# A change to a kernel

A Trainium2 kernel in raw Bass. Each change is traced through the code before it is run; then its result is given, and at the end why.

## The inputs

From the reference program:

~~~python
D_MODEL = 1024
BATCH = 1
SEQ = 256
DEPTH = 2
MIX_WIDTH = D_MODEL
SSD_HEADS = 8
SSD_HEAD_DIM = 64
SSD_INNER = SSD_HEADS * SSD_HEAD_DIM
SSD_GROUPS = 2
SSD_STATE = 128
SSD_CONV = 4
SSD_CHUNK = 256
SSD_XBC = SSD_INNER + 2 * SSD_GROUPS * SSD_STATE
SC_HEADS = 4
SC_HEAD_DIM = 64
SC_WIDTH = SC_HEADS * SC_HEAD_DIM
SC_CONV = 3
NSA_HEADS = 4
NSA_HEAD_DIM = 64
NSA_WIDTH = NSA_HEADS * NSA_HEAD_DIM
NSA_KV = NSA_HEAD_DIM
CMP_BLOCK = 32
CMP_STRIDE = 16
CMP_HIDDEN = 128
SEL_BLOCK = 64
SEL_TOPK = 16
SEL_LOCAL = 2
WINDOW = 512
Q_BLOCK = 128
ROPE_THETA = 10000.0
D_FF = 2752
FFN_CONV = 3
EPS = 1e-6
NEG = -1e30
FORCE = 1e9
IN_SIZES = (SSD_INNER, SSD_XBC, SSD_HEADS, SC_WIDTH, SC_WIDTH, SC_WIDTH, NSA_WIDTH,
            NSA_KV, NSA_KV, NSA_KV, NSA_KV, NSA_KV, NSA_KV, 3 * NSA_HEADS)
N_IN = sum(IN_SIZES)
GRID_W = 64
CTX_LEN = 256
N_MIXERS = 4
N_MOD = 9
D_FF_2 = 2816
ROPE_BASE = 10000.0
ROPE_DIM = 64
NEG_INF = -1e30
MLA_HEADS = 8
MLA_Q_RANK = 512
MLA_NOPE = 128
def setup_inputs(seed=0):
    out = dict(first_inputs(seed))
    for name, value in second_inputs(seed + 1).items():
        if name != "x":
            out[name + "_2"] = value
    return out
def setup_inputs(seed=0):
    import zlib
    import numpy as np
    out = dict(_drawn_inputs(seed))
    spreads = {}
    factors = {'ssd_d': 5.875,
     'ssd_norm_w': 3.509,
     'cmp_k_pos': 8.0,
     'cmp_v_pos': 8.0,
     'ffn_norm_w': 3.17,
     'ffn_conv_b': 3.16,
     'final_norm_w': 2.776,
     'mod_b_2': 2.872,
     'norm_g_2': 8.0,
     'final_norm_g_2': 2.802,
     'mla_q_norm_2': 8.0,
     'mla_kv_norm_2': 8.0,
     'swa_sink_2': 8.0}
    for name, (base, spread) in spreads.items():
        noise = np.random.default_rng([zlib.crc32(name.encode()), seed]).standard_normal(out[name].shape)
        drawn = base * np.exp(spread * noise) if base else spread * noise
        out[name] = jnp.asarray(drawn.astype(out[name].dtype))
    for name, factor in factors.items():
        out[name] = (out[name] * factor).astype(out[name].dtype)
    return out
~~~

## The kernel

This version passes the check below. Parts that the changes do not touch are left out, as marked.

~~~python
from contextlib import ExitStack
import concourse.bass as bass
import numpy as np
from concourse import mybir
F32 = mybir.dt.float32
F32R = mybir.dt.float32r
ALU = mybir.AluOpType
ACT = mybir.ActivationFunctionType
AXX = mybir.AxisListType.X
P = 128
DM = 1024
KD = DM // P
T = 256
EPS = 1e-6
NEG = -1e30
LAYERS = 2
# ... lines 17 to 20 left out
FF1, FF1_TILES = 2752, 22
FF1_UP = [f"l{_l}_up" for _l in range(LAYERS)]
CMP_BLOCK, CMP_STRIDE, N_CMP = 32, 16, 15
# ... lines 24 to 30 left out
RAW = 4
HALVES = 2
PANEL = 2048
HALF_FF = 11
DOWN = HALF_FF * P
RAW_W = T + 2
# ... lines 37 to 50 left out
IN_ORDER = (0, 1, 3, 7, 8, 9, 10, 11, 12, 5, 6, 4)
# ... lines 52 to 60 left out
SPLIT_AT = {}
# ... lines 62 to 67 left out
        SPLIT_AT[_at] = len(SPLIT_AT)
# ... lines 69 to 96 left out
ORDER, RAW_AT = [], {}
# ... lines 98 to 102 left out
    RAW_AT[_name, _n] = _k
# ... lines 104 to 109 left out
    out, at = {}, 0
# ... lines 111 to 126 left out
        self.at = {}
    def take(self, name, n):
        base = self.at.get(name, 0)
        self.at[name] = base + n
        return base
class Chain:
    def __init__(self, eng, sem):
        self.eng, self.sem, self.n = eng, sem, 0
    def __call__(self, ins):
        self.n += 1
        ins.then_inc(self.sem, 1)
        self.eng.wait_ge(self.sem, self.n)
def raw_slot(name, n):
    return RAW_AT[name, n] % RAW
def landed_value(name, n):
    return RAW_AT[name, n] // RAW * 16 + 16
# ... lines 143 to 145 left out
def ff1_pair(name, n):
    return name in FF1_UP and n == FF1_TILES - 1
def landed_part(name, n, x):
    first, blocks = half_used(name, n)
    if blocks:
        return x[:, 0:PANEL].rearrange("p (t k c) -> p t k c", t=2, k=KD)[:, :, :, 0:64]
    return x[:, 0:KD * P if first else panel_width(name, n)]
def split_part(name, n, x):
    first, blocks = half_used(name, n)
    at = KD * P if (name, n) == raws_of(name, 1)[-1] and name.endswith("_in") else 0
# ... lines 156 to 161 stand in the diff
def k_half(x, i):
    return x[:, 0:PANEL].rearrange("p (t k c) -> p t k c", t=2, k=KD)[:, :, i * (KD // 2):(i + 1) * (KD // 2), :]
def pair_tile_of(name, m):
    return name == "m1b_down" and m < KD - 1
def half_slot(name, n):
    return SPLIT_AT[name, n] % HALVES
def two_blocks(nc, xT, ctxT, params_d, consts_d, weights, out_d):
    ctx = ExitStack()
    with ctx:
        bytes_at = [nc.sbuf_base + 31 & ~31]
        def sb(name, shape, dt=F32, at=None):
            off = bytes_at[0] if at is None else at
            size = 4 * int(np.prod(shape[1:])) + 31 & ~31
            if at is None:
                bytes_at[0] += size
            assert off + size <= nc.sbuf_usable_end, name
            return nc.alloc_sbuf_tensor_at("sb_" + name, shape, dt, offset=off)
        sems = {}
        def S(name):
            if name not in sems:
                sems[name] = ctx.enter_context(nc.semaphore(name))
            return sems[name]
        raw = [sb(f"raw{s}", [P, PANEL]) for s in range(RAW)]
        w_hi = [sb(f"w_hi{s}", [P, PANEL], F32R) for s in range(HALVES)]
        w_lo = [sb(f"w_lo{s}", [P, PANEL], F32R) for s in range(HALVES)]
        res = sb("res", [P, KD, 2 * T])
        H = bytes_at[0]
# ... lines 189 to 194 stand in the diff
        turns = sb("turns", [P, 2, T], at=H + 20480)
        tpos = sb("tpos", [P, CMP_BLOCK * N_CMP + 20], at=H + 23552)
        tpos_of = tpos[:, 0:CMP_BLOCK * N_CMP].rearrange("p (c i n) -> p c i n", c=2, i=CMP_BLOCK // 2)
        kvr = sb("kvr", [P, T], at=H + 25600)
        kvv = sb("kvv", [P, T], at=H + 28672)
        sct = sb("sct", [P, 2, T], at=H + 26624)
# ... lines 201 to 218 left out
        rstd = sb("rstd", [P, 2 * T])
        rstd_of, rstd_squared = rstd[:, T:2 * T], sq_sum[:, T:2 * T]
        inv = {n: sb(f"inv{n}", [P, P]) for n in (1024, 512, 256)}
        A = bytes_at[0]
# ... lines 223 to 228 left out
        decays = [sb(f"decays{i}", [P, 2, 384], at=H + at) for i, at in enumerate((16384, 29696))]
# ... lines 230 to 233 left out
        prod = sb("prod", [P, 2 * T], at=A + 4096)
        ucv = sb("ucv", [P, 2, 2, 2 + T], at=A + 6144)
        products = sb("products", [P, DM], at=A + 6144)
# ... lines 237 to 243 stand in the diff
        hid_parts = sb("hid_parts", [P, P])
        pick = sb("pick", [P, 2, N_CMP])
        stat = sb("stat", [P, 2, 32])
# ... lines 247 to 253 left out
        bank = [ctx.enter_context(nc.psum_tensor(f"bank{b}", [P, 512], F32)) for b in range(8)]
# ... lines 255 to 265 left out
        U, at = region(0, U_TILES, UW)
        xc, at = region(at, 8, T)
        xdt, at = region(at, 2, INNER)
        yss = U[:, 0:4, PAD:UW]
        nsa_y = U[:, 4:6, PAD:UW]
        krq, at = region(at, 4, T)
        tm, at = region(at, 2, TM)
        acsT, at = region(at, T)
        nPCT, at = region(at, 2, P)
        lat_hi = sb("lat_hi", [P, 6, 512], F32R, at=M)
        lat_lo = [sb(f"lat_lo{i}", [P, 3, 512], F32R, at=H + 16384 * i + 10240) for i in range(2)]
        key_rope, at = region(6 * 512, 512)
# ... lines 278 to 288 left out
        sq_q, at = region(KD * 2 * T, 8, T)
        sq_qrot, at = region(at, 8, T)
        sq_k, at = region(at, SWA_KV, 512)
        sq_v, at = region(at, 4, T)
# ... lines 293 to 297 left out
            return pair_bank(p, 6) if p else bank[5]
        def lat_unit(u):
            p, b = u // 4, u % 4
# ... lines 301 to 310 stand in the diff
            q = (l * N_MOD + c) * KD + k
            return modT[:, q, s:s + 1]
        def ctx_scaled(k):
# ... lines 314 to 340 left out
        def _(sp):
            for q in (0, 2, 3):
                sp.dma_start(res[:, 2 * q:2 * q + 2, 0:T], xT[:, 2 * q:2 * q + 2, :]).then_inc(S(f"x_in{q}"), 16)
            sp.sem_inc(S("raw_free"), RAW)
            for k, (name, n, width) in enumerate(ORDER):
# ... lines 346 to 351 left out
                sp.wait_ge(S("raw_free"), k + 1)
                slot = raw_slot(name, n)
# ... lines 354 to 357 left out
                if begin:
                    sp.dma_start(raw[slot][:, 0:begin], src[:, 0:begin]).then_inc(S("front_landed"), 16)
                sp.dma_start(raw[slot][:, begin:width], src[:, begin:width]).then_inc(S(f"landed{slot}"), 16)
# ... lines 361 to 365 left out
        def _(pool):
# ... lines 367 to 375 left out
                    nc.gpsimd.tensor_tensor(cc, cc, U[:, U_SCH + t, PAD:UW], ALU.mult).then_inc(S("short_prod"), 1)
            def mixed_lows(l):
                for k, src, highs in ((6, nsa_y[:, 0, :], 1), (4, sct[:, 0, :], 3)):
# ... lines 379 to 387 stand in the diff
                    nc.gpsimd.tensor_tensor(sq_sum[:, a:b], sq[:, k % 2, a:b], sq_sum[:, a:b],
                                            ALU.add).then_inc(S("sq_added"), 1)
                    added += 1
# ... lines 391 to 395 left out
        def _(pe):
# ... lines 397 to 400 left out
            def mm3(out, w, x, start, stop):
                (wh, wl), (xh, xl) = w, x
                mm(out, wh, xh, start, False)
                mm(out, wh, xl, False, False)
                return mm(out, wl, xh, False, stop)
            def mm_beside(out, w, pair, start, stop):
                wh, wl = w
                mm(out, wh, pair, start, False)
# ... lines 409 to 416 stand in the diff
                if k < KD // 2:
                    pe.wait_ge(S("entry_low"), ENTERED[name, n])
                else:
                    return panel(name, n)
                slot = half_slot(name, n)
                return w_hi[slot], w_lo[slot]
            def whole(name, n):
                slot = raw_slot(name, n)
                pe.wait_ge(S(f"landed{slot}"), landed_value(name, n))
                return raw[slot]
            def both(pair, *index):
                return tuple(x[index] for x in pair)
            def cols(w, a, n=P):
                return both(w, slice(None), slice(a, a + n))
# ... lines 431 to 533 left out
            def project_by_stream(name, ready):
# ... lines 535 to 537 left out
                for n in range(KD // 2):
                    w = panel(name, n)
                    for s, at in ((0, slice(0, T)), (1, slice(T, 2 * T))) if n == KD // 2 - 1 else ((0, slice(0, 2 * T)),):
                        for t in range(2):
# ... lines 542 to 554 left out
                            if n < KD // 2 - 1:
                                last.then_inc(S("panels_used" if t else "half_panel"), 1)
                            else:
                                last.then_inc(S("panels_used" if s and t else "part_done"), 1)
                return sums
            def down_by_stream(name, mid_base):
# ... lines 561 to 566 left out
                for m in range(KD):
# ... lines 568 to 574 left out
                    last.then_inc(S("panels_used" if m < KD - 2 else "part_done"), 1)
                for m in (KD - 2, KD - 1):
# ... lines 577 to 582 left out
                    last.then_inc(S("panels_used"), 1)
                return sums
            def project(name, N, ready):
                b = take("res_done", KD)
                h = h_of(N)
                for n in range(KD // 2):
                    w = panel(name, n)
                    for t in range(2):
# ... lines 591 to 598 left out
                        last.then_inc(S("panels_used" if t else "half_panel"), 1)
            def down(name, N, mid_base):
# ... lines 601 to 604 left out
                for n in range(KD * per):
# ... lines 606 to 609 left out
                    for k in range(HALF_FF):
# ... lines 611 to 615 left out
                        else:
                            last = mm3(bank[4 + m % 2][:, 0:N], cols(w, k * P), both(f, slice(None), at), *edges)
                    last.then_inc(S("panels_used"), 1)
            def up(name, count, N, sem, ready=None, first=0):
                b = take(sem, count)
                h = h_of(N)
                for n in range(first, count):
# ... lines 623 to 625 left out
                    for half in range(2):
                        o = bank[2 * (n % 2) + half][:, 0:N]
                        for k in range(KD):
                            if ready and n == half == 0:
                                ready(k)
                            last = mm3(o, cols(w, (half * KD + k) * P), both(h, slice(None), k), k == 0, k == KD - 1)
                    last.then_inc(S("panels_used"), 1)
                return b
            def ffn1_raw(l):
# ... lines 635 to 643 stand in the diff
                        pe.wait_ge(S("up_evac"), b + n - 1)
                    if n == 0:
# ... lines 646 to 658 stand in the diff
                b = take("ff_mid", FF2_TILES)
                def step(n, w, half, k):
                    return mm3(bank[2 * (n % 2) + half][:, 0:RAW_W], cols(w, (half * KD + k) * P),
                               [x[:, :] for x in raw_of(k, True)],
                               k == 0, k == KD - 1)
                for n in range(FF2_TILES):
                    w = panel(name + "_up", n)
                    if n >= 2:
                        pe.wait_ge(S("ff_mid"), b + n - 1)
                    if n == 0:
                        pe.wait_ge(S("shift_split"), 1)
                        for half in range(2):
                            for k in range(KD - 1):
                                ready(k)
                                step(n, w, half, k)
# ... lines 674 to 679 left out
                    last.then_inc(S("panels_used"), 1)
# ... lines 681 to 687 left out
            def mixers(l):
                L = f"l{l}"
# ... lines 690 to 694 left out
                if l:
                    pe.wait_ge(S("high"), SPLIT_AT[L + "_in", 0] + 1)
                for k in range(KD):
                    if l == 0 and k < KD - 2:
                        pe.wait_ge(S("front_high"), k // 2 + 1)
                    elif l == 0:
                        pe.wait_ge(S("high"), 1)
# ... lines 702 to 714 left out
                last.then_inc(S("panels_used"), 1)
                slot = half_slot(L + "_in", IN_ORDER[1])
                pe.wait_ge(S("high"), SPLIT_AT[L + "_in", IN_ORDER[1]] + 1)
# ... lines 718 to 732 left out
                last.then_inc(S("panels_used"), 1)
# ... lines 734 to 1053 left out
            def lat_flips(u):
                W = lat_unit(u)[3]
# ... lines 1056 to 1216 left out
        def _(act):
            take = Tally().take
            def run(out, in_, func, **kw):
                return nc.scalar.activation(out, in_, func, **kw)
            def panel_done(name, n):
                act.wait_ge(S("panels_used"), SPLIT_AT[name, n] + 1)
            def high(name, n):
# ... lines 1224 to 1230 left out
            def entry_high(name, n, i):
                slot = raw_slot(name, n)
# ... lines 1233 to 1287 left out
            def res_square(N, layers=False):
# ... lines 1289 to 1292 left out
                def tile(k):
# ... lines 1294 to 1296 left out
                    if layers:
                        run(h_thin[0][:, k, :], res[:, k, 0:T], ACT.Identity,
                            scale=par("attn_norm1", k, k + 1)).then_inc(S("norm_high"), 1)
# ... lines 1300 to 1367 left out
            def first_input():
                slot, s = raw_slot("l0_in", 0), half_slot("l0_in", 0)
                for i in range(4):
                    if i == 0:
                        act.wait_ge(S("front_landed"), 16)
                    if i == 2:
                        first_squared((KD - 2, KD - 1))
                        act.wait_ge(S(f"landed{slot}"), landed_value("l0_in", 0))
                    at = slice(*FRONT[i])
                    run(w_hi[s][:, at], raw[slot][:, at], ACT.Copy).then_inc(S("front_high" if i < 3 else "high"), 1)
# ... lines 1378 to 1385 left out
            def project_raw(name, after, gain, shifted=False):
# ... lines 1387 to 1389 left out
                def tile(k):
                    act.wait_ge(S("res_done"), b + k + 1)
                    run(raw_of(k, shifted)[0][:, 0:T], res[:, k, 0:T], ACT.Identity, scale=gain(k)).then_inc(S("norm_high"), 1)
# ... lines 1393 to 1398 left out
                high(after, 1)
# ... lines 1400 to 1408 left out
            def ffn1(l, after):
                name = f"l{l}"
                u = take("up_evac", FF1_TILES)
                p = take("product_ready", FF1_TILES)
                g = take("gate_ready", FF1_TILES)
                fh = hidden(f_hi, T)
# ... lines 1415 to 1420 stand in the diff
                    if k > 2:
                        act.wait_ge(S("sq_added"), ctx_adds + k - 2)
                    out = sq_sum if k == 0 else sq[:, k % 2, :]
# ... lines 1424 to 1427 left out
                def mid_high(n):
                    act.wait_ge(S("product_ready"), p + n + 1)
                    run(fh[:, n, :], prod[:, n % 2 * T:(n % 2 + 1) * T], ACT.Copy).then_inc(S("mid_high"), 1)
                def tile(n, ahead):
# ... lines 1432 to 1435 left out
                    act.wait_ge(S("up_evac"), u + n + 1)
                    pair = ff1_pair(name + "_up", n)
                    if pair:
                        act.wait_ge(S("pair_taps"), l + 1)
                    for half in range(1 if pair else 2):
# ... lines 1441 to 1446 stand in the diff
                        ctx_square(n - 12)
                sweep(name + "_up", FF1_TILES, tile, name + "_down")
                high(name + "_down", 2)
                gated(FF1_TILES - 1)
                mid_high(FF1_TILES - 1)
# ... lines 1452 to 1455 left out
            def down_to_streams(name, after):
# ... lines 1457 to 1461 left out
                def tile(k):
# ... lines 1463 to 1467 left out
                    run(out[:, T:2 * T], res[:, k, 0:T], ACT.Square, scale=par("final1", k, k + 1)).then_inc(S("norm_sq"), 1)
                def body(n, ahead):
                    if n == 0:
                        act.wait_ge(S("norm_sum"), c + 1)
                        run(rstd[:, T:2 * T], bank[7][:, T:2 * T], ACT.Sqrt, bias=eps[:, :]).then_inc(S("rms_done"), 1)
# ... lines 1473 to 1483 left out
                run(rstd[:, 0:T], bank[7][:, T:2 * T], ACT.Identity, bias=eps_squared[:, :]).then_inc(S("first_copy"), 1)
                act.wait_ge(S("first_mix"), 1)
                run(rstd[:, 0:T], rstd[:, 0:T], ACT.Sqrt).then_inc(S("rms_done"), 1)
                run(rstd[:, T:2 * T], bank[7][:, 0:T], ACT.Sqrt, bias=eps[:, :]).then_inc(S("rms_done"), 1)
# ... lines 1488 to 1511 left out
                sweep(name + "_up", FF2_TILES, tile, name + "_down")
# ... lines 1513 to 1522 left out
            def mixers(l):
                L = f"l{l}"
# ... lines 1525 to 1561 left out
                def conditions(first, end):
                    for i in range(first, end if l == 0 else first):
                        if i >= 8 and i % 4 == 0:
                            act.wait_ge(S("cond_spread"), i // 4 - 1)
                        run(cond_diag[:, i // 4 % 2, i % 4 * P:(i % 4 + 1) * P], ident, ACT.Copy,
                            scale=par("cond", i, i + 1)).then_inc(S("cond_diag"), 1)
# ... lines 1568 to 1601 left out
                act.wait_ge(S("raw_free"), RAW_AT[L + "_cmp", 1] + 1 + RAW)
                run(hid_parts[:, :], bank[6][:, 0:P], ACT.Copy).then_inc(S("hid_copied"), 1)
# ... lines 1604 to 1628 left out
                def ssd_exp(t):
                    act.wait_ge(S("ssd_gap"), d + t + 1)
                    p = decays[t % 2][:, :, :]
                    run(p, p, ACT.Exp, scale=-1.0).then_inc(S("ssd_exp"), 1)
                def exps(u):
                    q, W, s = u % 2, nsa_unit(u)[3], stat[:, u % 2, :]
                    act.wait_ge(S("nsa_max"), n0 + u + 1)
                    for h2 in range(2):
                        for r in range(2):
                            p, at = nP[:, q, h2, r * W:(r + 1) * W], 3 * h2 + 1 + r
                            run(p, p, ACT.Exp, bias=s[:, 6 + at:7 + at], scale=0.125, accum_out=s[:, 12 + at:13 + at])
                    for h2 in range(2):
                        p = nPC[:, q, h2, 0:N_CMP]
                        last = run(p, p, ACT.Exp, bias=s[:, 6 + 3 * h2:7 + 3 * h2], scale=0.125)
                    last.then_inc(S("nsa_exp"), 1)
                def copies(u):
                    W = nsa_unit(u)[3]
# ... lines 1646 to 1650 left out
                    run(nPCT[0:N_CMP, :, :], bank[6 + u % 2][0:N_CMP, P:3 * P].rearrange("p (h t) -> p h t", h=2),
                        ACT.Copy).then_inc(S("nsa_turned"), 1)
                def out(u):
                    i, _, qs, _ = nsa_unit(u)
                    act.wait_ge(S("nsa_prod"), n0 + u + 1)
                    run(nsa_y[:, i, qs], bank[6 + u % 2][:, 0:P], ACT.Copy).then_inc(S("nsa_out"), 1)
                def nsa_high(i):
                    act.wait_ge(S("nsa_out"), n0 + 2 * i + 2)
                    run(h_thin[0][:, 6 + i, :], nsa_y[:, i, :], ACT.Copy).then_inc(S("mix_high"), 1)
                square_y, _ = square_apart(4, lambda k: yss[:, k, :], T, 1)
                head_sums = take("norm_sum", 0)
                def root_y():
                    act.wait_ge(S("norm_sum"), head_sums)
                    sums = bank[1][:, 0:8].rearrange("p (b c) -> p b c", b=2)[:, :, 0]
                    run(rstd[:, 0:2], sums, ACT.Sqrt, bias=eps[:, :]).then_inc(S("rms_done"), 1)
# ... lines 1666 to 1683 left out
                exps(1)
                out(0)
                exps(2)
                squares(0, 1, 2)
                evacuate(10)
# ... lines 1689 to 1697 stand in the diff
                panel_done(L + "_in", IN_ORDER[11])
                nsa_high(0)
                copies(3)
                for at, i in enumerate((1, 0)):
                    act.wait_ge(S("sc_ready"), 2 * l + at + 1)
                    run(h_thin[0][:, 4 + i, :], sct[:, i, :], ACT.Copy).then_inc(S("mix_high"), 1)
                high_y = take("ssd_scaled", 4)
                for k in range(4):
                    act.wait_ge(S("ssd_scaled"), high_y + k + 1)
                    run(h_thin[0][:, k, :], yss[:, k, :], ACT.Copy).then_inc(S("ssd_high"), 1)
# ... lines 1708 to 1711 left out
                project_raw(L + "_out", L + "_up", lambda k: par(f"ffn_norm{l}", k, k + 1))
# ... lines 1713 to 1732 left out
            def latents(n, i):
# ... lines 1734 to 1740 left out
                for k in (2 * n, 2 * n + 1):
                    run(lat_hi[:, k, :], lat[:, k, :], ACT.Copy).then_inc(S("q_high"), 1)
# ... lines 1743 to 1745 left out
            for k in range(2):
                act.wait_ge(S("lat_normed"), k + 1)
                run(lat_hi[:, 4 + k, :], lat[:, 4 + k, :], ACT.Copy).then_inc(S("kv_high"), 1)
# ... lines 1749 to 1752 left out
            run(key_rope, bank[2][:, :], ACT.Copy).then_inc(S("lat_evac"), 1)
# ... lines 1754 to 1757 left out
            def pair_evac(p, tiles):
                qn, qr, qrot, kn, vv = pairs[p % 2]
                dst = [kn[:, 0, :], kn[:, 1, :], vv[:, 0:2, :], vv[:, 2:4, :], qn[:, 0, :], qn[:, 1, :], qr]
                for t in tiles:
# ... lines 1762 to 1768 left out
                    run(dst[t], src, ACT.Copy).then_inc(S("pair_evac"), 1)
# ... lines 1770 to 1780 left out
            def lat_copy(u, h2):
                W = lat_unit(u)[3]
# ... lines 1783 to 1785 left out
                run(latPT[:, h2, 0:W], bank[4 + h2][:, 0:W], ACT.Copy).then_inc(S("lat_turned"), 1)
# ... lines 1787 to 1847 left out
            def swa_copies(u):
                for h2 in range(2):
# ... lines 1850 to 1852 left out
                    run(swPT[:, u % 2, h2, :], bank[4 + h2][:, :], ACT.Copy).then_inc(S("swa_turned"), 1)
            def swa_high(u):
                i, _, q, _ = swa_unit(u)
                act.wait_ge(S("swa_prod"), u + 1)
                run(h_thin[0][:, i, q], bank[6 + u % 2][:, 0:P], ACT.Copy).then_inc(S("swa_high"), 1)
# ... lines 1858 to 1871 left out
        def _(dve):
# ... lines 1873 to 1875 left out
            def panel_done(name, n):
                dve.wait_ge(S("panels_used"), SPLIT_AT[name, n] + 1)
            def low(name, n):
                dve.wait_ge(S("high"), SPLIT_AT[name, n] + 1)
                s = half_slot(name, n)
                for at in raws_of(name, n):
                    dve.wait_ge(S("raw_free"), RAW_AT[at] + RAW)
                    V.tensor_tensor(split_part(*at, w_lo[s]), landed_part(*at, raw[raw_slot(*at)]),
                                    split_part(*at, w_hi[s]).bitcast(F32), ALU.subtract).then_inc(S("raw_free"), 1)
            def front_low(name, i):
                if i == 0 and name == "l0_in":
                    dve.wait_ge(S("front_high"), 2)
                else:
                    dve.wait_ge(S("high"), SPLIT_AT[name, 0] + 1)
                if i:
                    dve.wait_ge(S("raw_free"), RAW_AT[name, 0] + RAW)
                s, at = half_slot(name, 0), slice(*FRONT_HALVES[i])
                V.tensor_tensor(w_lo[s][:, at], raw[raw_slot(name, 0)][:, at], w_hi[s][:, at].bitcast(F32),
                                ALU.subtract).then_inc(S("raw_free" if i else "front_low"), 1)
            def entry_low(name, n, i):
                if i == 0:
                    dve.wait_ge(S("entry_high"), ENTERED[name, n])
                else:
                    dve.wait_ge(S("high"), SPLIT_AT[name, n] + 1)
                    dve.wait_ge(S("raw_free"), RAW_AT[name, n] + RAW)
                s = half_slot(name, n)
                V.tensor_tensor(k_half(w_lo[s], i), k_half(raw[raw_slot(name, n)], i), k_half(w_hi[s], i).bitcast(F32),
                                ALU.subtract).then_inc(S("raw_free" if i else "entry_low"), 1)
            def mod_chunk(g):
                if g == 0:
                    dve.wait_ge(S("cond_act"), 4)
                slot = raw_slot("mod", g)
                dve.wait_ge(S(f"landed{slot}"), landed_value("mod", g))
                dve.wait_ge(S("raw_free"), RAW_AT["mod", g] + RAW)
# ... lines 1910 to 1912 left out
                dve.sem_inc(S("raw_free"), 1)
# ... lines 1914 to 1917 left out
            def mod_part(name, n, s):
# ... lines 1919 to 1921 left out
                slot = raw_slot("mod", g)
                if s == 0:
                    dve.wait_ge(S(f"landed{slot}"), landed_value("mod", g))
                else:
                    dve.wait_ge(S("raw_free"), RAW_AT["mod", g] + RAW)
                link(V.tensor_tensor_reduce(products[:, :], raw[slot][:, 0:DM], cond[:, s, :], 1.0,
                                            par("mod_b", g, g + 1), ALU.mult, ALU.add, modT[:, g, s:s + 1]))
                if s:
                    dve.sem_inc(S("raw_free"), 1)
            def sweep(name, count, body, after=None, defer=False):
# ... lines 1932 to 1938 stand in the diff
                            low(after, n + 2 - count)
                        if n < count - 1 or not defer:
                            chunks(name, n)
                    body(n, ahead)
            def mod_gain(l, j):
                q = (l * N_MOD + 3 * j + 1) * KD
                g = par("mod_norm", (3 * l + j) * KD, (3 * l + j + 1) * KD).unsqueeze(2).to_broadcast([P, KD, 2])
# ... lines 1946 to 1949 left out
            def rms(K, N):
                c = take("rms_done", 1)
                dve.wait_ge(S("rms_done"), c + 1)
                link(V.reciprocal(rstd[:, 0:N], rstd[:, 0:N]))
            def rms_by_token(i):
                c = take("rms_done", 1)
                dve.wait_ge(S("rms_done"), c + 1)
                V.reciprocal(rstd[:, 0:2], rstd[:, 0:2]).then_inc(S("rstd_ready"), 1)
# ... lines 1958 to 1961 left out
            def first_input():
# ... lines 1963 to 1977 left out
                dve.sem_inc(S("first_added"), 1)
# ... lines 1979 to 1981 left out
            def input_low(f, h, k, at, shift):
                hi, lo = (x[:, k, at] for x in h)
                if shift is None:
                    ins = V.tensor_tensor(lo, f, hi.bitcast(F32), ALU.subtract)
                else:
                    ins = V.scalar_tensor_tensor(lo, f, shift, hi.bitcast(F32), ALU.add, ALU.subtract)
                ins.then_inc(S("norm_split"), 1)
# ... lines 1989 to 2061 left out
            def add_tile(k, N, gate_of, at=None):
                src = bank[4 + k % 2] if at is None else at if gate_of else at(k)
                ins = residual_mod(k, src, *gate_of, N) if gate_of else residual_plain(k, src[:, 0:N])
                ins.then_inc(S("res_done"), 1)
# ... lines 2066 to 2089 left out
            def ffn1(l, after):
# ... lines 2091 to 2110 left out
                def pair_taps(n, j):
# ... lines 2112 to 2114 left out
                    V.scalar_tensor_tensor(c, ucv[:, j, 0, 1:1 + T], taps[:, 1:2], c, ALU.mult,
                                           ALU.add).then_inc(S("dve_tap"), 1)
                    dve.wait_ge(S("dve_tap"), steps + 3 * n + 2)
                    V.scalar_tensor_tensor(cva[gates, j, 1, :], ucv[values, j, 0, 0:T], taps[values, 0:1], c[values, :],
                                           ALU.mult, ALU.add).then_inc(S("dve_tap"), 1)
                    V.scalar_tensor_tensor(c[gates, :], ucv[gates, j, 0, 0:T], taps[gates, 0:1], c[gates, :],
                                           ALU.mult, ALU.add).then_inc(S("gate_ready"), 1)
                def tile(n, ahead):
# ... lines 2123 to 2135 stand in the diff
                    if n:
                        product(n - 1)
                    dve.wait_ge(S("conv_begun"), cb + n + 1)
                    if pair:
                        pair_taps(n, j)
                    else:
                        for tap in (1, 0):
                            for half in (1, 0):
                                c = cva[:, j, half, :]
                                w = params[:, w0 + 8 * n + 4 * half + tap:w0 + 8 * n + 4 * half + tap + 1]
                                ins = V.scalar_tensor_tensor(c, ucv[:, j, half, tap:tap + T], w, c, ALU.mult, ALU.add)
                                ins.then_inc(S("dve_tap" if tap or half else "gate_ready"), 1)
                            if tap:
                                dve.wait_ge(S("dve_tap"), steps + 3 * n + 2)
                    if n == FF1_TILES - 1:
                        mid_low(n - 1)
                    dve.wait_ge(S("dve_tap"), steps + 3 * n + 3)
                sweep(name + "_up", FF1_TILES, tile, name + "_down")
# ... lines 2154 to 2220 left out
            def shift_columns(l, c):
                q = (l * N_MOD + c) * KD
                hi, lo = (x[:, :, T:RAW_W] for x in raw_in)
                link(V.tensor_copy(hi, modT[:, q:q + KD - 1, :]))
                V.tensor_tensor(lo, modT[:, q:q + KD - 1, :], hi.bitcast(F32), ALU.subtract)
                hi, lo = (x[:, T:RAW_W] for x in raw_end)
                link(V.tensor_copy(hi, modT[:, q + KD - 1, :]))
                V.tensor_tensor(lo, modT[:, q + KD - 1, :], hi.bitcast(F32), ALU.subtract).then_inc(S("shift_split"), 1)
            def project_raw(name, after, gain, gate_of=None, at=None):
# ... lines 2230 to 2232 left out
                def raw_low(k):
                    dve.wait_ge(S("norm_high"), b + k + 1)
                    hi, lo = (x[:, 0:T] for x in raw_of(k, gate_of))
# ... lines 2236 to 2279 left out
                sweep(name + "_up", FF2_TILES, tile, name + "_down")
                mod_half(l, c)
                down(name + "_down", T, None, (l, c))
            def ffn2_wide(name, l, c, after, shift, **kw):
# ... lines 2284 to 2292 left out
                def landed(k, s):
# ... lines 2294 to 2307 left out
            def mixers(l):
# ... lines 2309 to 2375 left out
                def key_tiles(rs, xs):
# ... lines 2377 to 2380 left out
                    for c, kv in enumerate((kvr, kvv)):
                        tok = kv[:, :].rearrange("p (n j) -> p j n", j=CMP_STRIDE)
                        for half in range(2):
                            i = slice(8 * half, 8 * half + 8)
                            ps = par(f"pos{l}", 16 * c, 16 * c + 16)[:, i].unsqueeze(2).to_broadcast([P, 8, N_CMP])
                            ins = V.tensor_tensor(tpos_of[:, c, i, :], tok[:, 0:CMP_STRIDE:2, half:half + N_CMP], ps,
# ... lines 2387 to 2469 left out
                def maxes(u):
# ... lines 2471 to 2477 left out
                    for h2 in range(2):
                        ins = V.tensor_tensor_reduce(nPC[:, q, h2, 0:N_CMP], compressed(u)[:, N_CMP * h2:N_CMP * h2 + N_CMP],
# ... lines 2480 to 2482 left out
                def probs(u):
# ... lines 2484 to 2486 left out
                    for h2 in range(2):
                        p = nPC[:, q, h2, 0:N_CMP]
                        ins = V.tensor_tensor_reduce(p, p, keep[:, b, 0:N_CMP], 1.0, 0.0, ALU.mult, ALU.add,
# ... lines 2490 to 2495 left out
                    for h2 in range(2):
                        p = nPC[:, q, h2, 0:N_CMP]
                        V.tensor_scalar(p, p, s[:, 24 + 3 * h2:25 + 3 * h2], None, ALU.mult)
                        for r in range(2):
                            p, at = nP[:, q, h2, r * W:(r + 1) * W], 25 + 3 * h2 + r
                            ins = V.tensor_scalar(p, p, s[:, at:at + 1], None, ALU.mult)
                        ins.then_inc(S("nsa_probs"), 1)
# ... lines 2503 to 2511 left out
                def out(t):
                    dve.wait_ge(S("ssd_y"), d + t + 1)
                    if t == 2:
                        dve.wait_ge(S("in_evac"), e + 9)
                    link(V.scalar_tensor_tensor(yss[:, t, :], xc[:, t, :], par(f"d_skip{l}", t, t + 1),
                                                bank[6 + t % 2][:, 0:T], ALU.mult, ALU.add))
                    V.tensor_tensor(yss[:, t, :], yss[:, t, :], U[:, U_Z + t, PAD:UW], ALU.mult).then_inc(S("ssd_out"), 1)
# ... lines 2519 to 2526 left out
                for tb in range(2):
                    dve.wait_ge(S("x_turned"), 2 * l + tb + 1)
                    d8 = dt.rearrange("p (b h) -> p b h", b=2)[:, tb, :].unsqueeze(2).to_broadcast([P, HEADS, 64])
# ... lines 2530 to 2540 left out
                    mod_part("l1_in", IN_ORDER[7], 1)
                in_low(10)
                mats(2)
# ... lines 2544 to 2551 stand in the diff
                probs(1)
                in_low(11)
                probs(2)
                maxes(3)
# ... lines 2556 to 2565 stand in the diff
                dve.wait_ge(S("head_rstd_spread"), l + 1)
                y2 = take("ssd_high", 4)
                def scale_y(k):
                    V.scalar_tensor_tensor(yss[:, k, :], yss[:, k, :], par(f"ssd_norm{l}", k, k + 1), head_rstd,
# ... lines 2570 to 2596 left out
            def latent_split(k, hi, n, sem):
                dve.wait_ge(S(hi), n + 1)
# ... lines 2599 to 2617 left out
            def lat_max(u):
# ... lines 2619 to 2621 left out
                for h2 in range(2):
                    ins = V.tensor_tensor_reduce(latP[:, u % 2, h2, 0:W], bank[h2][:, 0:W], sq_sum[:, 0:W], 1.0, -3e38,
# ... lines 2624 to 2626 left out
            def lat_probs(u):
                W = lat_unit(u)[3]
# ... lines 2629 to 2666 left out
            def landed(k, s):
# ... lines 2668 to 2705 left out
            def swa_max(u):
# ... lines 2707 to 2709 left out
                for h2 in range(2):
                    ins = V.tensor_tensor_reduce(swS[:, u % 2, h2, :], bank[2 * (u % 2) + h2][:, :], sq[:, b, :], 1.0, -3e38,
# ... lines 2712 to 2767 left out
def constants():
    c = np.zeros((P, CONST_W), np.float32)
    def put(name, v):
        at, w = CONSTS[name]
# ... lines 2772 to 2779 left out
    half = 32
# ... lines 2781 to 2793 left out
    end = np.arange(16) * CMP_STRIDE + CMP_BLOCK - 1
# ... lines 2795 to 2805 left out
        at, w = PARAMS[name]
# ... lines 2807 to 2812 left out
    for name, first in MOD_FIRST.items():
# ... lines 2814 to 2898 left out
~~~

## The check

Each version is built for the chip and then run in the instruction-level simulator with its race detector on. The run must end, and the outputs must be finite and agree with the reference within bounds. A version can fail by a data race, a semaphore race, a deadlock, NaN or inf, wrong values, a read of memory that it has not written, or a refusal by the build. The simulator fills memory that was never written with NaN and refuses most reads of bytes that still belong to an earlier tile.

## Change 1, to the kernel above

~~~diff
--- before.py
+++ after.py
@@ -156,6 +156,9 @@
     if blocks:
         return x[:, at:at + KD * P].rearrange("p (k t c) -> p t k c", k=KD, t=2)
     return x[:, 0:KD * P if first else panel_width(name, n)]
+ADDED_LOWS = range(3, FF1_TILES - 1, 2)
+def low_is_added(name, n):
+    return name in FF1_UP and n in ADDED_LOWS
 ENTERED = [("mla_down", DOWN_ORDER[0]), ("mla_down", DOWN_ORDER[1]), ("m0b_up0", 1), ("m1a_up0", 0), ("m1a_up0", 1),
            ("swa_qkv", 0), ("swa_qkv", 1)]
 ENTERED = {at: i + 1 for i, at in enumerate(ENTERED)}
@@ -189,6 +192,8 @@
         bytes_at[0] += 32768
         h_wide = [sb(f"h_{n}", [P, KD, 2 * T], F32R, at=H + 16384 * i) for i, n in enumerate(("hi", "lo"))]
         h_thin = [sb(f"hx_{n}", [P, KD, T], F32R, at=H + 8192 * i) for i, n in enumerate(("hi", "lo"))]
+        raw_pair = sb("raw_pair", [P, KD - 1, 2, T], F32R, at=H + 16384)
+        spare_lo = sb("spare_lo", [P, PANEL], F32R, at=H + 8192)
         raw_in = [sb(f"raw_{n}", [P, KD - 1, RAW_W], F32R, at=H + 16384 + 7232 * i) for i, n in enumerate(("hi", "lo"))]
         ropet = sb("ropet", [P, 2, 2 * T], at=H + 16384)
         cbT = sb("cbT", [P, GROUPS, 384], at=H + 20480)
@@ -237,7 +242,7 @@
         raw_end = [sb(f"raw_end_{n}", [P, RAW_W], F32R, at=A + 6144 + 2048 * i) for i, n in enumerate(("hi", "lo"))]
         cond_diag = sb("cond_diag", [P, 2, 512], at=A + 4096)
         cva = sb("cva", [P, 2, 2, T], at=H)
-        raw_last = [sb(f"raw_last_{n}", [P, T], F32R, at=H + 4096 + 1024 * i) for i, n in enumerate(("hi", "lo"))]
+        raw_last = sb("raw_last", [P, 2, T], F32R, at=H + 4096)
         swS = sb("swS", [P, 2, 2, 512], at=A)
         swr = sb("swr", [P, 2, 2 * T], at=A)
         nPC = sb("nPC", [P, 2, 2, 16])
@@ -301,10 +306,18 @@
             return p, b, slice(b * P, (b + 1) * P), 512 if b < 2 else T
         def h_of(N):
             return h_wide if N > T else h_thin
+        def raw_beside(k):
+            return raw_last[:, :, :] if k == KD - 1 else raw_pair[:, k, :, :]
         def raw_of(k, shifted=False):
-            if k == KD - 1:
-                return raw_end if shifted else raw_last
-            return [x[:, k, :] for x in raw_in]
+            if not shifted:
+                return [raw_beside(k)[:, i, :] for i in range(2)]
+            return raw_end if k == KD - 1 else [x[:, k, :] for x in raw_in]
+        def up_bank(n, half):
+            return bank[(1, 3)[half] if n % 2 == 0 else (0, 2)[half]]
+        def lo_buffer(name, n):
+            if low_is_added(name, n) and n % 4 == 3:
+                return spare_lo
+            return w_lo[half_slot(name, n)]
         def hidden(half, N):
             return half[:, :].rearrange("p (n t) -> p n t", t=N)
         def mod(l, c, k, s):
@@ -379,9 +392,34 @@
                     pool.wait_ge(S("mix_high"), 4 * l + highs)
                     nc.gpsimd.tensor_tensor(h_thin[1][:, k, :], src, h_thin[0][:, k, :].bitcast(F32),
                                             ALU.subtract).then_inc(S("mixed_apart"), 1)
+            def low_begin(l, n):
+                name, i = FF1_UP[l], len(ADDED_LOWS) * l + ADDED_LOWS.index(n) + 1
+                pool.wait_ge(S("opposite"), i)
+                nc.gpsimd.dma_start(lo_buffer(name, n)[:, :], raw[raw_slot(name, n)][:, :],
+                                    accum_op=ALU.add).then_inc(S("low_added"), 16)
+            def low_end(l, n):
+                name, i = FF1_UP[l], len(ADDED_LOWS) * l + ADDED_LOWS.index(n) + 1
+                pool.wait_ge(S("low_added"), 16 * i)
+                pool.wait_ge(S("high"), SPLIT_AT[name, n] + 1)
+                pool.wait_ge(S("raw_free"), RAW_AT[name, n] + RAW)
+                pool.sem_inc(S("raw_free"), 1)
+            def added_lows(l, first, end):
+                for n in range(first, end, 2):
+                    low_begin(l, n)
+                    low_end(l, n)
             squares_at, added = 0, 0
             for i, (squares, adds, a, b) in enumerate(NORMS):
+                if i == 2:
+                    added_lows(0, 3, FF1_TILES - 1)
+                if i == 5:
+                    added_lows(1, 3, 17)
+                    low_begin(1, 17)
                 for k in range(1, adds + 1):
+                    if i == 5 and k == 3:
+                        low_end(1, 17)
+                        low_begin(1, 19)
+                    if i == 5 and k == 5:
+                        low_end(1, 19)
                     pool.wait_ge(S("norm_sq"), squares_at + k + 1)
                     if added:
                         pool.wait_ge(S("sq_added"), added)
@@ -409,8 +447,7 @@
                 return mm(out[:, 0:T], wl, pair[:, 0, :], False, stop)
             def panel(name, n):
                 pe.wait_ge(S("raw_free"), RAW_AT[raws_of(name, n)[-1]] + 1 + RAW)
-                slot = half_slot(name, n)
-                return w_hi[slot], w_lo[slot]
+                return w_hi[half_slot(name, n)], lo_buffer(name, n)
             def panel_part(name, n, k):
                 if (name, n) not in ENTERED:
                     return panel(name, n)
@@ -635,9 +672,8 @@
                 name = f"l{l}_up"
                 ready = split_input(T)
                 b = take("up_evac", FF1_TILES)
-                def step(n, w, half, k, start):
-                    return mm3(bank[1 - n % 2][:, half * T:(half + 1) * T], cols(w, (half * KD + k) * P),
-                               [x[:, 0:T] for x in raw_of(k)], start, k == KD - 1)
+                def step(n, w, half, k):
+                    return mm_beside(up_bank(n, half)[:, :], cols(w, (half * KD + k) * P), raw_beside(k), k == 0, k == KD - 1)
                 for n in range(FF1_TILES):
                     w = panel(name, n)
                     if n >= 2:
@@ -646,13 +682,13 @@
                         for half in range(2):
                             for k in range(KD - 1):
                                 ready(k)
-                                step(n, w, half, k, half == k == 0)
+                                step(n, w, half, k)
                             if half == 0:
                                 norm(KD, T, 1024)
                         ready(KD - 1)
                     for half in range(1 if ff1_pair(name, n) else 2):
                         for k in range(KD) if n else (KD - 1,):
-                            last = step(n, w, half, k, k == 0)
+                            last = step(n, w, half, k)
                     last.then_inc(S("panels_used"), 1)
             def ffn2_raw(name):
                 ready = split_input(T)
@@ -1415,6 +1451,11 @@
                 w0 = PARAMS[f"ffn_conv{l}"][0]
                 if l == LAYERS - 1:
                     ctx_adds = take("sq_added", KD - 2)
+                def opposite(n):
+                    act.wait_ge(S("panels_used"), SPLIT_AT[name + "_up", n] - 3)
+                    slot = raw_slot(name + "_up", n)
+                    act.wait_ge(S(f"landed{slot}"), landed_value(name + "_up", n))
+                    run(lo_buffer(name + "_up", n)[:, :], raw[slot][:, :], ACT.Copy, scale=-1.0).then_inc(S("opposite"), 1)
                 def ctx_square(k):
                     if k == 0:
                         act.wait_ge(S("ctx_in"), 16)
@@ -1441,6 +1482,8 @@
                         w, c = (params[:, w0 + 8 * n + 4 * half + i:w0 + 8 * n + 4 * half + i + 1] for i in (2, 3))
                         last = run(cva[:, j, half, :], ucv[:, j, half, 2:2 + T], ACT.Identity, scale=w, bias=c)
                     last.then_inc(S("conv_begun"), 1)
+                    if low_is_added(name + "_up", n + 3):
+                        opposite(n + 3)
                     if n:
                         mid_high(n - 1)
                     if l == LAYERS - 1 and 12 <= n < 12 + KD:
@@ -1689,9 +1732,9 @@
                 copies(1)
                 squares(3)
                 ahead(10)
+                exps(3)
                 out(1)
                 copies(2)
-                exps(3)
                 run(root_warm[:, :], eps[:, :], ACT.Sqrt)
                 out(2)
                 root_y()
@@ -1932,7 +1975,8 @@
                 for n in range(count):
                     def ahead():
                         if n + 2 < count:
-                            low(name, n + 2)
+                            if not low_is_added(name, n + 2):
+                                low(name, n + 2)
                         elif after == "l1_in":
                             front_low(after, n + 2 - count)
                         elif after and (n == count - 2 or not defer):
@@ -2123,13 +2167,13 @@
                     j = n % 2
                     panel_done(name + "_up", n)
                     pair = ff1_pair(name + "_up", n)
-                    if pair:
-                        V.tensor_tensor(ucv[:, j, 0, 2:2 + T], bank[1 - j][:, 0:T], rstd[:, 0:T],
-                                        ALU.mult).then_inc(S("up_evac"), 1)
-                    else:
-                        r = rstd[:, 0:T].unsqueeze(1).to_broadcast([P, 2, T])
-                        V.tensor_tensor(ucv[:, j, :, 2:2 + T], bank[1 - j][:, :].rearrange("p (a t) -> p a t", a=2), r,
-                                        ALU.mult).then_inc(S("up_evac"), 1)
+                    for half in range(1 if pair else 2):
+                        u = ucv[:, j, half, 2:2 + T]
+                        ins = V.tensor_tensor(u, up_bank(n, half)[:, 0:T], up_bank(n, half)[:, T:2 * T], ALU.add)
+                    link(ins)
+                    u = ucv[:, j, 0:1 if pair else 2, 2:2 + T]
+                    r = rstd[:, 0:T].unsqueeze(1).to_broadcast([P, 1 if pair else 2, T])
+                    V.tensor_tensor(u, u, r, ALU.mult).then_inc(S("up_evac"), 1)
                     if n >= 2:
                         mid_low(n - 2)
                     ahead()
@@ -2544,8 +2588,8 @@
                 out(1)
                 mats(3)
                 scale_in(9)
+                out(2)
                 probs(0)
-                out(2)
                 maxes(1)
                 out(3)
                 maxes(2)
@@ -2556,10 +2600,10 @@
                 short_conv(0)
                 short_conv(1)
                 probs(3)
+                low(f"l{l}_out", 0)
                 roots = take("rms_done", 1)
                 dve.wait_ge(S("rms_done"), roots + 1)
                 V.reciprocal(rstd[:, 0:2], rstd[:, 0:2]).then_inc(S("head_rstd_ready"), 1)
-                low(f"l{l}_out", 0)
                 scale_in(11)
                 short_gate(1)
                 short_gate(0)
~~~

### Trace

1. Hunks in order.
- `ADDED_LOWS = range(3, 21, 2)`: panels 3, 5, ..., 19, nine per layer.
- `raw_pair` [P,7,2,256] at H+16384; `spare_lo` 8192 B at H+8192; `raw_last` one [P,2,T] at H+4096.
- `raw_beside`, `raw_of`, `up_bank`, `lo_buffer` are new or rewritten.
- Pool: `low_begin`, `low_end`, `added_lows`; semaphores `opposite`, `low_added`, `raw_free`.
- PE: `panel` returns `lo_buffer`; `ffn1_raw` uses `mm_beside` in banks 1/3 and 0/2.
- ACT: `opposite(n + 3)`; `exps(3)` moves before `out(1)`.
- DVE: the sweep skips added lows; evacuation becomes one add per half plus one multiply; `out(2)` moves before `probs(0)`; `low(out, 0)` moves before the head reciprocal.

2. Space. `raw_pair` takes 7·2·256·4 = 14336 B, ending at H+30720 inside the 32768 B of H. `spare_lo` ends at H+16384, exactly where `raw_pair` starts. `cva` fills H..H+4096 and `raw_last` H+4096..H+6144. These live FFN buffers are disjoint.

3. Do the new rows of `raw_pair` land on live mixer data? Row 5 is H+26624..28672, which is `sct`; row 4 covers `kvr`. ACT writes row k after `res_done` b+k+1. That result needs a whole output projection over all eight `h_thin` tiles, hence the `sct` reads by ACT and Pool have finished. The old `raw_in` covered almost the same range.

4. Names. `project_raw` writes `raw_of(k, shifted)[0][:, 0:T]`, now `raw_beside(k)[:, 0, :]`. `raw_low` writes index 1. PE reads `raw_beside(k)`, both written under that name. The shifted branch still returns `raw_end` and `raw_in`, so FFN 2 is unchanged.

5. Arithmetic of the product. `mm_beside` adds wh·[xh|xl] over 512 columns and wl·xh over columns 0:256. The sum of the halves is wh·xh + wh·xl + wl·xh, the old three terms. One output is 2048 B, one bank.

6. PSUM flags. Previously the two halves shared a bank, hence `half == k == 0`. Now each half has its own bank, and `k == 0` starts each once: banks 1 and 3 for n=0, banks 0 and 2 for n=1. For n=2 PE waits `up_evac` b+1, the evacuation of tile 0, before reopening 1 and 3. For n=21 it waits b+20, tile 19. The increment sits on the multiply, behind a `link` on the last add; the first add precedes it on DVE. Its completion is covered if completions follow that engine's FIFO order: the Trainium skill (TensorE) gives ACT/DVE strict FIFO. The bank of `norm(KD, T, 1024)` is left out; a use of bank 3 would matter only for n=0.

7. DVE evacuation: `V.tensor_tensor(u, up_bank(n, half)[:, 0:T], up_bank(n, half)[:, T:2 * T], ALU.add)`. Both tensor inputs are in PSUM. The Trainium skill (PSUM) says a VectorE instruction may take one tensor input from PSUM; with two, the chip reads the second as zeros and reports nothing. On silicon the wh·xl term would be lost, a term of the size of the input's rounding residue. This does not close: it is a real fault on the chip. Whether the builder refuses it, or the simulator models the zeros, is not shown. The skill's description, an instruction that runs without error, does not itself give a refusal.

8. The multiply reads and writes `ucv[:, j, ...]` after the `link`. The first half's add has no wait of its own. The Trainium skill (VectorE) puts same-engine staleness between consecutive instructions and says one intervening DVE op removes it; the second add intervenes. The shape is [P,2,T], or [P,1,T] for the pair tile, matching `r`.

9. Low part by DMA. ACT writes −raw rounded to F32R, that is −hi; the DMA adds raw, leaving raw − hi. Accumulate and the F32R destination's cast both require SWDGE, and `nc.gpsimd.dma_start` is that. Destination and source are both [P,2048].

10. Buffer reuse. n=3, 7, 11, 15, 19 use `spare_lo`; 5, 9, 13, 17 use the odd `w_lo`. The previous user is n−4, whose used value is SPLIT_AT[n]−4+1 = SPLIT_AT[n]−3, exactly the wait. For n=3 this is panel 0 used, so the projection from `h_thin[1]` is finished. For n=5 it is panel 1. Panel 21 is DVE's in `w_lo`; its `high` follows the use of panel 19, later than 17.

11. Accumulate hazards. `opposite` waits for `landed`, Pool waits for `opposite`, and PE waits for `raw_free`, raised only after `low_added` reaches 16i. Only one such DMA is in flight: each `low_end` precedes the next `low_begin`. Values run 16..144 in layer 0 and 160..288 in layer 1.

12. Is `raw_free` exact with several contributors? `low_end` waits `RAW_AT + RAW` before adding 1, and DVE's `low` and mod chunks wait likewise. Each count is met by one ordered increment.

13. Deadlock in the sweep. At ACT tile 0, `opposite(3)` comes after `conv_begun`, so DVE is not held. Pool for n=3 needs `high(3)`, issued by ACT around tile 1, and the raw before it, freed by DVE at tile 0. Middle: n=11 needs `opposite` at tile 8, `high` at tile 9. No backward edge appears.

14. Layer 1's last lows. `opposite(17)` is in ACT tile 14. Pool adds 1 and 2 use squares from tiles 13 and 14. `ctx_square(3)` at tile 15 needs add 1, available. `low_end(17)` needs `high(17)`, about tile 15; `opposite(19)` is in tile 16, ahead of that tile's square. Add 3 then releases `ctx_square(5)` at tile 17; add 5 comes after `low_end(19)`, for `ctx_square(7)` at tile 19. The chain advances. The `NORMS` indices 2 and 5 rest on an omitted table, though `k == 5` fits its `KD - 2` = 6 adds.

15. Moved mixer calls. `exps(3)` waits `nsa_max` for unit 3, which DVE raises after `probs(2)`, and `exps(2)` precedes on ACT. `copies(1)` also precedes, so the reused parity-1 probabilities have been turned. Would unit 3's scores on PE need `out(1)`? The PE lines and `compressed` are left out, so no cycle is shown. `out(2)` waits `ssd_y` and `in_evac`, not `probs(0)`; PE's order is again left out. The moved `low(out, 0)` waits only `high` and `raw_free`.

16. Weighing. Semaphore counts, addresses and reuse close with exact numbers. The riskiest access is the two-PSUM add of step 7; no printed line closes it, and it could end as a refusal or as lost precision. What is known is a silent behaviour of the chip, and the lost term is small against bounds that are not shown. The second risk is the moved `exps(3)`. The forecast is a narrow pass; the buffer reuse is closed by `SPLIT_AT[name + "_up", n] - 3`.

Verdict before the run: it passes the check (chance of passing: 60 in 100).

### Result

The version was refused by the build.

~~~text
AssertionError: tensor_tensor: in0 and in1 cannot both be in PSUM; an instruction reads at most one non-scalar input from PSUM (copy one to SBUF first)
  line 2633, in _: ffn1(l, f"l{l + 1}_in" if l + 1 < LAYERS else "m0a_up0")
  line 2197, in ffn1: sweep(name + "_up", FF1_TILES, tile, name + "_down")
  line 1986, in sweep: body(n, ahead)
  line 2172, in tile: ins = V.tensor_tensor(u, up_bank(n, half)[:, 0:T], up_bank(n, half)[:, T:2 * T], ALU.add)
~~~

## Trying a fix

Step 7 of the trace found this: `in0` and `in1` of the add in `tile` are the two halves of `up_bank(n, half)`, both in PSUM. The open point is settled: the build refuses it. A repair can bring `[:, T:2 * T]` into SBUF first, and `ucv` itself can hold it.

~~~diff
--- before.py
+++ after.py
@@ -2169,6 +2169,9 @@
                     pair = ff1_pair(name + "_up", n)
                     for half in range(1 if pair else 2):
+                        ins = V.tensor_copy(ucv[:, j, half, 2:2 + T], up_bank(n, half)[:, T:2 * T])
+                    link(ins)
+                    for half in range(1 if pair else 2):
                         u = ucv[:, j, half, 2:2 + T]
-                        ins = V.tensor_tensor(u, up_bank(n, half)[:, 0:T], up_bank(n, half)[:, T:2 * T], ALU.add)
+                        ins = V.tensor_tensor(u, up_bank(n, half)[:, 0:T], u, ALU.add)
                     link(ins)
                     u = ucv[:, j, 0:1 if pair else 2, 2:2 + T]
~~~

Each instruction now has at most one PSUM input. The two copies end in a `link`, the adds in a second, and the multiply that raises `up_evac` follows both, so the banks and `ucv` stay guarded. No space is added, and the pair tile still touches half 0 only. The remaining risk is a fault that the refusal hid: the accumulating DMAs, Pool's place in `NORMS`, or the moved `exps(3)`. A pass is somewhat more likely than not. Chance of passing: 70 in 100.

The patched version passed the check.

The pass confirms that, with the copies, the build takes the evacuation and the values agree; the patched version was not run on a chip. The patch cures the fault: the copies and the adds each read one PSUM tensor, and the multiply reads none. It keeps the whole change, at the price of two more VectorE copies per tile, one for the pair tile. The accumulating DMAs and the moved calls passed with it.

## Why change 1 failed

The deciding rule is that a VectorE instruction takes at most one non-scalar input from PSUM. The build's message states it, and step 7 names it. Before the change, `mm3` added all three terms into the same 256 columns, so evacuation was one multiply of `bank[1 - j]` in PSUM by `rstd` in SBUF, and nothing had to be joined.

On a chip. The build refuses this version, so no program exists and nothing reaches a chip.

The trace in hindsight. Step 7 found the line and the rule, then left open whether the builder would refuse it. Step 16 turned this into "a narrow pass", assuming that an operand form which the hardware rules forbid would get through the build. The check as printed counts "a refusal by the build" as a failure. Step 16 did rank this access first, but an illegal operand on every evacuation, met on every schedule, called for a forecast of failure. That the term is small does not make the operand legal.

Step 10 has a false count. For n=3 the wait `SPLIT_AT[name + "_up", n] - 3` equals the index of up panel 0. It shows that every panel before panel 0 has been used, not panel 0 itself. The last output-projection panel is thus done, so the conclusion about `h_thin[1]` stands.

The second risk named, the moved `exps(3)`, is also in the patched version, which passed.

To carry over. When a matmul is regrouped so that partial sums land in separate PSUM columns, check the memory of both inputs of the instruction that joins them. Count two PSUM tensor inputs on VectorE as a build refusal.
